# A change to a kernel

A Trainium2 kernel in raw Bass. Each change is traced through the code before it is run; then its result is given, and at the end why.

## The inputs

From the reference program:

~~~python
D_MODEL = 1024
BATCH = 1
SEQ = 2048
DEPTH = 1
EXPAND = 2
D_MIX = EXPAND * D_MODEL
D_CONV = D_MIX // 2
D_GMLP = D_MIX - D_CONV
CONV_GROUPS = 8
CONV_GROUP_DIM = D_CONV // CONV_GROUPS
GMLP_HEADS = 8
GMLP_HEAD_DIM = D_GMLP // GMLP_HEADS
CONV_WIDTH = 31
CONV_HALF = CONV_WIDTH // 2
CHUNK = 128
EPS = 1e-6
D_IN = 3 * D_CONV + 3 * D_GMLP
SPLITS = (D_CONV, 2 * D_CONV, 3 * D_CONV, 3 * D_CONV + D_GMLP, 3 * D_CONV + 2 * D_GMLP)
_first_inputs = first_inputs
_narrow_inputs = first_inputs
D_MIX_2 = D_MODEL
HYENA_WIDTH = D_MIX_2 // 2
POOL_WIDTH = D_MIX_2 - HYENA_WIDTH
HYENA_ORDER = 2
N_DIRECTIONS = 2
SHORT_CONV = 3
FILTER_EMB = 33
FILTER_BANDS = (FILTER_EMB - 1) // 2
FILTER_HIDDEN = 64
FAST_DECAY_PCT = 0.3
SLOW_DECAY_PCT = 1.5
DECAY_TARGET = 1e-2
POOL_WINDOWS = (2, 4, 8, 16)
POOL_GROUP = POOL_WIDTH // len(POOL_WINDOWS)
HYENA_IN = (HYENA_ORDER + 1) * HYENA_WIDTH
PROJ_WIDTH = HYENA_IN + HYENA_WIDTH + 2 * POOL_WIDTH
GRID_W = 64
ATT_HEADS = 8
def setup_inputs(seed=0):
    out = dict(first_inputs(seed))
    for name, value in second_inputs(seed + 1).items():
        if name != "x":
            out[name + "_2"] = value
    for name, value in third_inputs(seed + 2).items():
        if name != "x":
            out[name + "_3"] = value
    return out
def setup_inputs(seed=0):
    import zlib
    import numpy as np
    out = dict(_drawn_inputs(seed))
    spreads = {}
    factors = {'b_out_3': 8.0}
    for name, (base, spread) in spreads.items():
        noise = np.random.default_rng([zlib.crc32(name.encode()), seed]).standard_normal(out[name].shape)
        drawn = base * np.exp(spread * noise) if base else spread * noise
        out[name] = __import__('jax').numpy.asarray(drawn.astype(out[name].dtype))
    for name, factor in factors.items():
        out[name] = (out[name] * factor).astype(out[name].dtype)
    return out
~~~

## The kernel

This version passes the check below. Parts that the changes do not touch are left out, as marked.

~~~python
import math
from contextlib import ExitStack
import numpy as np
import concourse.bass as bass
from concourse import mybir
F32 = mybir.dt.float32
F32R = mybir.dt.float32r
ACT = mybir.ActivationFunctionType
ALU = mybir.AluOpType
AXX = mybir.AxisListType.X
S_LEN = 2048
D = 1024
# ... lines 13 to 19 left out
        self.c, self.sem, self.step, self.n, self.at = c, sem, step, n, {}
    def up(self, ev):
        self.n[0] += self.step
        if self.c.counting:
            assert ev not in self.at, ev
            self.at[ev] = self.n[0]
        assert self.at[ev] == self.n[0], ev
        return self.sem, self.step
# ... lines 28 to 32 left out
        return self.sem, max(self.at.values(), default=0)
class Count:
    def wait_ge(self, sem, value):
        return self
    def then_inc(self, sem, value):
        return self
# ... lines 39 to 45 left out
        self.c, self.banks = c, banks
        self.restart()
        self.bank, self.before = {}, {}
# ... lines 49 to 53 left out
        self.before[key] = self.held.get(b)
        self.held[b] = key
        self.bank[key] = b
# ... lines 57 to 59 left out
def make_context(nc, ctx, A):
    c = K()
    c.nc, c.A, c.counting = nc, A, True
# ... lines 63 to 78 left out
    c.banks = Banks(c, c.P)
# ... lines 80 to 85 left out
    def view(name, off, *dims, r=False):
        n = 1
        for d in dims:
            n *= d
        assert off + n <= c.NF, (name, off, dims)
        v = nc.alloc_sbuf_tensor_at(name, [128, n], F32R if r else F32, offset=base + 4 * off, align_bytes=4)[:, :]
        if len(dims) == 2:
            return v.rearrange("p (a b) -> p a b", b=dims[1])
        if len(dims) == 3:
            return v.rearrange("p (a b c) -> p a b c", b=dims[1], c=dims[2])
        return v
    c.view = view
    c.ident = view("ident", take(128), 128)
# ... lines 99 to 101 left out
    c.pcol = view("pcol", take(512), 4, 128)
    c.base = c.top
    c.R0 = 1330
    c.R1 = c.R0 + 16384
    c.R2 = c.R0 + 32768
    c.HH = [view(f"hh{tb}", c.R0 + 8192 * tb, 8, 512, r=True) for tb in range(4)]
    c.HL = [view(f"hl{tb}", c.R0 + 8192 * tb + 4096, 8, 512, r=True) for tb in range(4)]
# ... lines 109 to 113 left out
    c.by_act, c.by_dve = sig("bank_read_by_act"), sig("bank_read_by_dve")
# ... lines 115 to 123 left out
    return c.by_act[key] if key in c.by_act.at else c.by_dve[key]
def take_bank(e, c, key, banks=None):
    banks = banks or c.banks
    p = banks.take(key)
    before = banks.before[key]
    if before is not None:
        e.wait_ge(*emptied(c, before))
    return p
# ... lines 132 to 134 left out
class Stream:
# ... lines 136 to 139 left out
        self.todo, at = [], 0
# ... lines 141 to 144 left out
    def load(self, e, n):
        c = self.c
        if n >= len(self.tiles):
            return
        if n >= 2:
            e.wait_ge(*c.w_lo[self.blk, n - 2])
        dram, col = self.tiles[n]
        e.dma_start(self.raw[:, n % 2, :].rearrange("p (k n) -> p k n", k=8),
                    dram[:, col:col + 128].rearrange("(k p) n -> p k n", p=128)).then_inc(*c.w_raw[n % 2].up((self.blk, n)))
# ... lines 154 to 156 left out
    def high(self, e, n):
        c = self.c
        e.wait_ge(*c.w_raw[n % 2][self.blk, n])
        e.activation(self.H[:, n % self.ring, 0:1024], self.raw[:, n % 2, :], ACT.Copy).then_inc(*c.w_hi.up((self.blk, n)))
# ... lines 161 to 165 left out
    def cols(self, e, p, n, tb, pieces=range(8)):
# ... lines 167 to 173 left out
    def rows(self, e, out, n, i):
        c, s = self.c, n % self.ring
        tb, j = i // 4, (i % 4) * 128
# ... lines 177 to 184 left out
def out_half(e, c, p, KT, yh, yl, WO, h, before=None):
# ... lines 186 to 197 left out
def transform_constants():
# ... lines 199 to 217 left out
    wa = np.zeros((128, 2, 128))
    wb = np.zeros((128, 2, 128))
    for e in range(2):
        wa[e::2, e, :] = wk[:64]
        wb[:, e, e::2] = wai
    k["k_wa"] = wa.reshape(128, 256)
# ... lines 224 to 228 left out
    for b in range(32):
        for q in range(2):
            j = 2 * b + q
            re, im = slice(64 * q, 64 * q + 32), slice(64 * q + 32, 64 * q + 64)
            if j:
                th = TWO_PI * ((n2 * (j + 128 * k2)) % 4096) / 4096
                cs, sn = np.cos(th), np.sin(th)
                wx[re, b, 0, q], wx[im, b, 0, q] = cs, sn
                wx[re, b, 1, q], wx[im, b, 1, q] = -sn, cs
                wi[0, q, :, b, q, 0, :], wi[1, q, :, b, q, 0, :] = cs.T, -sn.T
                wi[0, q, :, b, q, 1, :], wi[1, q, :, b, q, 1, :] = sn.T, cs.T
# ... lines 240 to 256 left out
    L = S_LEN
# ... lines 258 to 264 left out
    tb = np.stack([2048 - n - 32 * i for n in range(32)])
# ... lines 266 to 273 left out
    for g, w in enumerate((2, 4, 8, 16)):
# ... lines 275 to 282 left out
def window_constants():
    win = np.zeros((2, 4, 16, 3, 32), np.float32)
    rwin = np.zeros((2, 4, 16, 12), np.float32)
    for pat, (q0, k0) in enumerate(((0, 0), (16, 8), (48, 32))):
# ... lines 287 to 297 left out
PROWS1 = [("c", 8), ("norm_g", 8), ("conv_b", 8), ("conv_ln_g", 8), ("conv_ln_b", 8), ("pre_norm_g_2", 8),
          ("conv_b_2", 12), ("pool_scale_2", 4), ("norm_h_g_2", 4), ("norm_p_g_2", 4), ("conv_w_2", 36)]
PROWS2 = [("b_in_3", 36), ("hg_norm_gain_3", 4), ("lb_fwd_logits_3", 8), ("lb_bwd_logits_3", 8),
          ("b_ada", 24), ("sg_ln_g", 8), ("sg_ln_b", 8)]
def flat_rows(a):
    while len(a.shape) > 1:
        letters = " ".join("abcd"[:len(a.shape)])
        a = a.rearrange(f"{letters} -> ({letters})")
    return a.rearrange("(r p) -> r p", p=128)
def param_cols(c):
    cols = {}
    for tile, table in enumerate((PROWS1, PROWS2)):
        at = 0
        for name, n in table:
            cols[name] = (tile, at, n)
            at += n
    def col(name):
        t, a, n = cols[name]
        return c.pcol[:, t, a:a + n]
    def convw(j, ch):
        r = j * 8 + ch
        return c.pcol[:, 2 + r // 124, r % 124:r % 124 + 1]
    c.cols, c.col, c.convw = cols, col, convw
def b1_layout(c):
    L = c.b1 = K()
    R0, R2, view, take = c.R0, c.R2, c.view, c.take
    param_cols(c)
# ... lines 325 to 331 stand in the diff
    tiles = [(w_in, col * 128) for ch in range(8) for col in (8 + ch, ch, 16 + ch, 40 + ch, 24 + ch)] + \
            [(w_in, 4096 + g * 128) for g in range(8)]
    L.W = Stream(c, 1, R2, 4, tiles, lambda n: 2 if n > 40 and n % 2 else 1)
    L.srow = view("ada_row", R2 + 8192, 2048)
    L.grow, L.brow = view("gate_row_sb", R2 + 10240, 1024), view("gate_bias", R2 + 11264, 1024)
    L.tmp = view("ht_tmp", R2 + 6144, 4, 512)
    L.junk = view("b1_junk", R2 + 6144, 1024)
    L.praw = view("par_raw", R2 + 8192, 4, 128)
    o = R2 + 10240
    L.AP = [view("conv_in0", o, 2080), view("conv_in1", o + 2080, 2080)]
    L.CV = view("conv_acc", o + 4160, 2048)
    L.sgt = view("b1_sig", o + 6208, 2, 512)
    L.ost = view("b1_ost", o + 7232, 2, 512)
    L.bst = view("v_stats", take(384), 16, 24)
    L.mv, L.rs = view("v_mv", take(32), 16, 2), view("v_rs", take(16), 16)
    L.s2 = view("x1_ss", take(32), 2, 16)
    L.WO = view("wo1", R0, 16, 2048, r=True)
    L.woraw = view("wo1_raw", R2 + 12288, 4, 1024)
    L.LD = view("o1_ld", R2, 4, 1024)
    L.BT, L.wsT = view("sg_bias", R2 + 4096, 8, 128), view("w_s_t", R2 + 5120, 8, 128)
    L.fg, L.gate = view("final_g", R2 + 6144, 1024), view("gate_b", R2 + 7168, 1024)
    p = [R2 + 8192, R2 + 12288]
    L.yh = [view(f"o1_yh{q}", p[q], 2, 1024, r=True) for q in range(2)]
    L.yl = [view(f"o1_yl{q}", p[q] + 2048, 2, 1024, r=True) for q in range(2)]
    L.sq = [view(f"o1_sq{q}", p[q] + 1024, 1024) for q in range(2)]
    L.red = [view(f"o1_red{q}", p[q] + 3072, 256) for q in range(2)]
    L.mu = [view(f"o1_mu{q}", p[q] + 3328, 128) for q in range(2)]
    L.rsd = [view(f"o1_rsd{q}", p[q] + 3456, 128) for q in range(2)]
    L.X, L.CB = view("o1_x", R2 + 16384, 1024), [L.LD[:, 0, :], view("o1_conv", R2 + 17408, 1024)]
    L.T = [view(f"o1_t{q}", p[q], 1024) for q in range(2)] * 8
    L.T[15] = L.CB[1]
    L.sq0 = view("o1_sq_first", p[0] + 2048, 1024)
    L.GR = c.nc.dram_tensor("gate_row", (1024,), F32, kind="Internal").ap()
    L.VR = c.nc.dram_tensor("v_rows", (S_LEN, D), F32, kind="Internal").ap()
    L.slots, n = [], 0
    for ch in range(8):
        L.slots += [("w", n), ("w", n + 1)]
        for tb in range(4):
# ... lines 370 to 374 left out
        for tb in range(4):
# ... lines 376 to 381 left out
    L.conv, jobs = {}, []
    for at, s in enumerate(L.slots):
        many = {"glu": 4, "a": 4, "gate": 4, "bg": 2, "u": 2, "v": 6, "conv": 62}.get(s[0], 0)
        L.conv[at], jobs = jobs[:many], jobs[many:]
        if s[0] == "conv":
            jobs = [(s[1], h, j) for h in range(2) for j in range(31)]
    L.conv_rest = jobs
    L.ostr, L.sgr, L.sg_user = {}, {}, {}
# ... lines 390 to 397 left out
    L.ost_at = {n: s for s, n in L.ostr.items()}
    sig, dsig = c.sig, c.dsig
    L.par_zero, L.par_ld, L.par_tr = sig("par_zero"), dsig("par_ld"), sig("par_turned")
    L.x_ld = [dsig(f"x_ld{q}") for q in range(4)]
    L.ost_out = [dsig(f"b1_out{q}", L.x_ld[q]) for q in range(2)]
    L.wa_ld = [dsig(f"w_ada_ld{q}") for q in range(2)]
    L.brow_ld = dsig("gate_bias_ld")
    L.stat, L.scaled = sig("b1_row_stats"), sig("b1_rows_scaled")
    L.ada, L.ms_done = sig("ada_done"), sig("ada_shift_scale")
    L.gate_st = dsig("gate_row_st")
    L.pads = sig("conv_pads")
    L.conv_step = sig("conv_step")
    L.cv_out = [dsig(f"conv_out{h}") for h in range(2)]
    L.ws_ld = [dsig(f"w_scale_ld{q}", s) for q, s in enumerate(L.wa_ld + [L.brow_ld, L.gate_st])]
    L.bn = sig("v_stats_done")
    L.wo_ld = [dsig(f"wo_ld{r}") for r in range(4)]
    L.wo_hi, L.wo_lo_dve, L.wo_lo_pool = sig("wo_hi"), sig("wo_lo_dve"), sig("wo_lo_pool")
    c.wo_ld, c.wo_hi, c.wo_lo_dve, c.wo_lo_pool = L.wo_ld, L.wo_hi, L.wo_lo_dve, L.wo_lo_pool
    L.mv_done, L.o_ld, L.c_ld = sig("v_mean_var"), [dsig(f"o1_ld{q}") for q in range(4)], dsig("o1_const_ld")
    L.o_act, L.o_dve, L.o_pool, L.o_pe = sig("o1_act"), sig("o1_dve"), sig("o1_pool"), sig("o1_pe")
    L.x_in = [dsig(f"x_in{q}", s) for q, s in enumerate(L.cv_out + L.o_ld[2:4])]
    L.cv_ld = [L.o_ld[0], dsig("o1_conv_ld", L.brow_ld)]
    L.xin, L.x1_st = dsig("o1_x_ld"), dsig("x1_st")
def b1_sp(e, c):
    L, A = c.b1, c.A
# ... lines 423 to 435 stand in the diff
            if j == 30:
                e.wait_ge(*L.conv_step[ch, h, 30])
                e.dma_start(c.Y[ch][:, h * 1024:(h + 1) * 1024], L.CV[:, h * 1024:(h + 1) * 1024]) \
                    .then_inc(*L.cv_out[h].up(ch))
    for at, s in enumerate(L.slots):
        if s[0] == "w":
            for n in L.W.todo[s[1]]:
                L.W.load(e, n + 2)
# ... lines 444 to 448 left out
        if s[0] == "v" and s[2] == 3 and s[3] % 4 == 2:
# ... lines 450 to 456 left out
            if i == 2:
                e.wait_ge(*c.proj[1, 44, ("v", 14)])
                e.wait_ge(*c.w_lo[1, 47])
                e.wait_ge(*L.ada["gate", 7])
# ... lines 461 to 470 left out
def b1_gate_part(e, c, q):
    L = c.b1
# ... lines 473 to 476 left out
    if q >= 2:
        e.wait_ge(*L.ada["gate", q - 2])
    e.dma_start(L.wg[q % 2], c.A["w_ada"][0][:, 2048 + 128 * q:2176 + 128 * q].rearrange("(k p) n -> p k n", p=128)).then_inc(*L.wa_ld[q % 2].up(q))
def b1_wo_load(e, c, k):
    L = c.b1
# ... lines 482 to 487 left out
    L = c.b1
    e.dma_start(L.CB[i % 2].rearrange("p (k t) -> p k t", k=8), by_channels(c.Y[0:8], i)).then_inc(*L.cv_ld[i % 2].up(("conv", i)))
def b1_gate_load(e, c, i):
    L = c.b1
    e.dma_start(L.LD[:, 1, :].rearrange("p (k t) -> p k t", k=8), by_channels(c.GD[0:8], i)).then_inc(*L.o_ld[1].up(i))
def b1_v_load(e, c, i):
    L = c.b1
    e.dma_start(L.LD[:, 2, :], L.VR[i * 128:(i + 1) * 128, :]).then_inc(*L.o_ld[2].up(i))
def b1_u_load(e, c, i):
    L = c.b1
    e.dma_start(L.LD[:, 3, :].rearrange("p (k t) -> p k t", k=8), by_channels(c.Y[8:16], i)).then_inc(*L.o_ld[3].up(i))
def b1_out_sp(e, c):
    L = c.b1
# ... lines 501 to 503 left out
    for i in range(16):
        if i < 15:
# ... lines 506 to 509 left out
            if i == 14:
                c.b2.W.load(e, 0)
# ... lines 512 to 515 left out
        if i == 15:
            e.wait_ge(*L.o_dve["l0", 15])
            c.b2.W.load(e, 1)
# ... lines 519 to 528 left out
    e.wait_ge(*L.o_pe["out", 15, 1])
    for j in range(4, 8):
        x1_load(e, c, j)
def b1_projected(c):
    L = c.b1
    return [c.proj[1, 46, ("v", 14)], c.w_lo[1, 47], c.by_act["v", 46, 3, 14], L.bn[3, 14, 1], L.cv_out[0][7], L.cv_out[1][7],
            L.ost_out[0].end(), L.ost_out[1].end(), L.wo_lo_dve[1, 10], L.wo_lo_pool[1, 11]]
# ... lines 536 to 550 stand in the diff
            if i:
                e.wait_ge(*L.stat["sq", i - 1])
            e.activation(L.junk, L.rows[i], ACT.Square, accum_out=L.ss[:, i:i + 1]).then_inc(*L.stat.up(("sq", i)))
    def factors(h):
        e.wait_ge(*L.stat["sq", 8 * h + 7])
# ... lines 556 to 585 stand in the diff
    for s in L.slots:
        if s[0] == "w":
            for n in L.W.todo[s[1]]:
                if n < 2:
                    continue
                if n == 2:
                    e.wait_ge(*c.ht_lo_dve[1, 30])
                    e.wait_ge(*c.ht_lo_pool[1, 31])
                if n == 3:
                    e.wait_ge(*L.ada["rows"])
                L.W.free(e, n, lambda m: (m, 3) if m < 40 else (m - m % 2, ("v", 14)))
                L.W.high(e, n)
# ... lines 598 to 606 left out
        elif s[0] in ("gate", "v"):
# ... lines 608 to 615 left out
            else:
# ... lines 617 to 619 left out
                e.activation(L.ost[:, r % 2, :], c.banks[s][:, :], ACT.Copy).then_inc(*c.by_act.up(s))
# ... lines 621 to 636 left out
    L = c.b1
    if r >= 2:
        e.wait_ge(*L.ost_out[r % 2][1, r - 2])
        before = L.ost_at[r - 2]
        if before[0] == "v":
            e.wait_ge(*L.bn[before[2], before[3], 1])
def b1_wo_high(e, c, k):
    L = c.b1
    e.wait_ge(*L.wo_ld[k % 4][1, k])
    e.activation(L.WO[:, k, 0:1024], L.woraw[:, k % 4, :], ACT.Copy).then_inc(*L.wo_hi.up((1, k)))
def b1_first_act(e, c, i):
    L, A = c.b1, c.A
# ... lines 649 to 653 left out
    elif i == 4:
        for g in range(2):
            e.wait_ge(*L.o_pe["wsT", g])
            e.activation(L.wsT[:, 4 * g:4 * g + 4, :].rearrange("p a b -> p (a b)"), c.banks["wsT", g][:, :], ACT.Copy) \
# ... lines 658 to 665 left out
    L, q = c.b1, i % 2
# ... lines 667 to 676 left out
    L, q = c.b1, i % 2
# ... lines 678 to 687 left out
def b1_out_act(e, c):
    L, A = c.b1, c.A
    for s in b1_projected(c):
        e.wait_ge(*s)
    def high(i):
        q = i % 2
        e.wait_ge(*L.o_pool["u", i])
        e.activation(L.yh[q][:, 1, :], L.LD[:, 3, :], ACT.Copy).then_inc(*L.o_act.up(("h1", i)))
        e.wait_ge(*L.o_dve["w", i])
        if i >= 2:
            e.wait_ge(*L.o_act["x1sq", i - 2])
        e.activation(L.yh[q][:, 0, :], L.CB[q], ACT.Copy).then_inc(*L.o_act.up(("h0", i)))
# ... lines 700 to 702 left out
        e.activation(T, L.X, ACT.Square, accum_out=s).then_inc(*L.o_act.up(("xsq", i)))
# ... lines 704 to 707 left out
        e.activation(T, L.X, ACT.Square, accum_out=L.s2[:, 1, i:i + 1]).then_inc(*L.o_act.up(("x1sq", i)))
    high(0)
# ... lines 710 to 716 left out
    for i in range(16):
        if i < 15:
            b1_squares(e, c, i + 1)
        else:
            e.wait_ge(*L.o_pool["l1", 15])
            c.b2.W.high(e, 0)
# ... lines 723 to 726 left out
        if i < 15:
            b1_norm_act(e, c, i + 1)
            high(i + 1)
    e.wait_ge(*c.by_dve["sp", 15, 1])
    c.b2.W.high(e, 1)
    for n in range(8):
        x1_high(e, c, n)
    result(15)
def b1_dve(e, c):
    L, col = c.b1, c.col
    e.memset(c.ones, 1.0).then_inc(*c.const_ms.up("ones"))
# ... lines 738 to 745 stand in the diff
            e.tensor_scalar(L.rows[i], L.rows[i], L.rstd[:, i:i + 1], None, ALU.mult).then_inc(*L.scaled.up(i))
    def turned(tb):
        for n in range(8 * tb + 1, 8 * tb + 8, 2):
            e.wait_ge(*c.rows_tr[1, n])
# ... lines 750 to 766 stand in the diff
        if n == 24:
            e.wait_ge(*c.rows_tr[1, 31])
        e.tensor_tensor(c.HL[tb][:, k, :], L.tmp[:, n % 4, :], c.HH[tb][:, k, :], ALU.subtract) \
            .then_inc(*c.ht_lo_dve.up((1, n)))
    for tb in range(4):
        for k in range(8):
            n = 8 * tb + k
# ... lines 774 to 796 left out
    for at, s in enumerate(L.slots):
# ... lines 798 to 813 left out
        elif s[0] == "v":
            kind, n, g, i = s
            r = L.ostr[s]
            if (g == 2 and i) or (g == 3 and i == 0):
# ... lines 818 to 820 left out
                e.wait_ge(*L.ada["gate", q])
# ... lines 822 to 834 left out
    L = c.b1
# ... lines 836 to 838 left out
    L = c.b1
# ... lines 840 to 858 left out
    L, q = c.b1, i % 2
# ... lines 860 to 877 left out
    L, q = c.b1, i % 2
# ... lines 879 to 904 left out
    L = c.b1
# ... lines 906 to 946 left out
def b1_pool(e, c):
    L = c.b1
    for n in range(2):
        L.W.low(e, n)
    for tb in range(4):
# ... lines 952 to 958 left out
    for q, (a, b) in enumerate(((0, 15), (2063, 2080))):
        for h in range(2):
            e.memset(L.AP[h][:, a:b], 0.0).then_inc(*L.pads.up(2 * q + h))
    for s in L.slots:
        if s[0] == "w":
            for n in L.W.todo[s[1]]:
                if n >= 2:
                    L.W.low(e, n)
# ... lines 967 to 980 left out
    for i in range(16):
# ... lines 982 to 984 left out
        else:
            for n in range(2):
                c.b2.W.low(e, n)
# ... lines 988 to 991 left out
    L = c.b1
    vb, ug = L.LD[:, 2, :], L.LD[:, 3, :]
    e.wait_ge(*c.by_dve["sp", i, 1])
    e.wait_ge(*L.o_ld[3][i])
    e.tensor_tensor(ug, ug, vb, ALU.mult).then_inc(*L.o_pool.up(("u", i)))
def b1_pe(e, c):
# ... lines 998 to 1034 stand in the diff
            yield k
    for s in L.slots:
        if s[0] in ("glu", "a", "gate", "bg", "u"):
            kind, n, ch, tb = s
            p = take_bank(e, c, s)
            e.wait_ge(*c.w_lo[1, n])
            L.W.cols(e, p, n, tb, pieces(tb) if n == 0 else range(8)).then_inc(*c.proj.up((1, n, tb)))
        elif s[0] == "v":
            kind, n, g, i = s
            p = take_bank(e, c, s)
            e.wait_ge(*c.w_lo[1, n + 1])
            L.W.rows(e, p[:, 0:256], n, i)
            L.W.rows(e, p[:, 256:512], n, i + 1).then_inc(*c.proj.up((1, n, ("v", i))))
# ... lines 1048 to 1053 left out
    for i in range(15):
# ... lines 1055 to 1064 left out
        for h in range(2):
            p = take_bank(e, c, ("out", 1, i, h))
# ... lines 1067 to 1072 left out
def b1_last_out(e, c):
    L = c.b1
    yh, yl, WO = L.yh[1], L.yl[1], L.WO
    p = [take_bank(e, c, ("out", 1, 15, h)) for h in range(2)]
# ... lines 1077 to 1094 left out
def b1_gate_row(e, c, q):
    L = c.b1
    p = take_bank(e, c, ("gate", q))
    e.wait_ge(*L.wa_ld[q % 2][q])
    for k in range(8):
        t = e.matmul(p[0:1, 0:128], L.cs[:, k:k + 1], L.wg[q % 2][:, k, :], start=k == 0, stop=k == 7)
    t.then_inc(*L.ada.up(("gate", q)))
def b1_first_pe(e, c, i):
    L = c.b1
    if i == 4:
        e.wait_ge(*L.c_ld["ws"])
        wsr = L.X.rearrange("p (a b) -> p a b", b=128)
        for g in range(2):
            p = take_bank(e, c, ("wsT", g))
            for j in range(4):
                t = e.transpose(p[:, j * 128:(j + 1) * 128], wsr[:, 4 * g + j, :], c.ident)
            t.then_inc(*L.o_pe.up(("wsT", g)))
    elif i == 6:
        for g in range(2):
            p = take_bank(e, c, ("sum", g))
# ... lines 1115 to 1118 left out
def b1_means(e, c, i):
    L = c.b1
    p = take_bank(e, c, ("st", i))
# ... lines 1122 to 1124 left out
    for g in range(2):
        p = take_bank(e, c, ("sp", i, g))
# ... lines 1127 to 1130 left out
def x1_load(e, c, i):
# ... lines 1132 to 1134 left out
    e.dma_start(c.b2.rows[:, i % 8, :], c.X1[i * 128:(i + 1) * 128, :]).then_inc(*c.row_ld[i % 8].up((2, i)))
def x1_scaled(e, c, i):
    L = c.b2
    e.wait_ge(*c.row_ld[i % 8][2, i])
    e.wait_ge(*c.b1.o_act["rstd2a" if i < 12 else "rstd2", 1])
    e.tensor_scalar(L.rows[:, i % 8, :], L.rows[:, i % 8, :], c.rstd2[:, i:i + 1], None, ALU.mult).then_inc(*L.scaled.up(i))
def x1_turn(e, c, n):
    L, tb, k = c.b2, n // 8, n % 8
    p = take_bank(e, c, ("ht", 2, n))
    for j in range(4):
        if k == 0:
            e.wait_ge(*L.scaled[4 * tb + j])
        t = e.transpose(p[:, j * 128:(j + 1) * 128], L.rows[:, (4 * tb + j) % 8, k * 128:(k + 1) * 128], c.ident)
    t.then_inc(*c.rows_tr.up((2, n)))
def x1_high(e, c, n):
    tb, k, pre = n // 8, n % 8, c.col("pre_norm_g_2")
    e.wait_ge(*c.rows_tr[2, n])
    e.activation(c.HH[tb][:, k, :], c.banks["ht", 2, n][:, :], ACT.Copy, scale=pre[:, k:k + 1]).then_inc(*c.ht_hi.up((2, n)))
def x1_low(e, c, n):
    tb, k, pre = n // 8, n % 8, c.col("pre_norm_g_2")
# ... lines 1155 to 1157 left out
def b2_layout(c):
    L = c.b2 = K()
    R0, R2, view, sig, dsig = c.R0, c.R2, c.view, c.sig, c.dsig
# ... lines 1161 to 1163 left out
    L.W = Stream(c, 2, R2, 3, [(w_in, q * 128) for q in cols], lambda n: 1)
    o = R2 + 8192
    L.rows = view("b2_rows", o, 8, 1024)
    L.B = [view(f"b2_b{i}", o + 2064 * i, 2064) for i in range(4)]
    L.ost = view("b2_ost", o + 8256, 4, 512)
    L.ec = view("edge_counts", o + 10304, 4, 16)
    at_pw = c.take(512)
    L.pw = view("pool_w", at_pw, 4, 128)
    L.WF, L.Z, L.H = view("mlp_w", o + 8256, 3, 128), view("mlp_z", o + 8640, 512), view("mlp_h", o + 9152, 512)
    L.V, L.Q, L.fc = view("mlp_v", o + 9664, 512), view("mlp_q", at_pw, 512), view("mlp_fc", o + 10304, 8)
    L.GG = c.nc.dram_tensor("filter_hidden", (128, S_LEN), F32, kind="Internal").ap()
    L.slots = []
# ... lines 1176 to 1192 left out
    for q in range(12):
# ... lines 1194 to 1198 left out
        if q:
            L.slots.append(("turn", q - 1))
        L.slots.append(("taps", q))
    L.slots.append(("turn", 11))
    L.ostr = {}
# ... lines 1204 to 1207 left out
    L.pw_ld, L.ec_ld = dsig("pool_w_ld", B.wa_ld[0]), dsig("edge_ld", B.wa_ld[1])
    L.scaled = sig("b2_rows_scaled", B.scaled)
    L.pads, L.pool_step, L.taps = sig("b2_pads", B.pads), sig("pool_step"), sig("taps")
    L.mixed, L.turned = sig("pool_mixed", B.par_tr), sig("time_turned")
    L.st_out = dsig("time_out", B.cv_out[0])
    L.zero, L.m_ld, L.z_ld0, L.g_st = sig("mlp_zero"), dsig("mlp_ld"), dsig("mlp_z_ld", B.wa_ld[0]), dsig("hidden_st", B.par_ld)
    L.mlp_pe, L.mlp_dve, L.mlp_act = sig("mlp_pe"), sig("mlp_dve"), sig("mlp_act")
    L.TT, L.ST = L.B[2][:, 0:2048], L.B[3][:, 0:2048]
    o = R0 + 49929
    at_w = [R0, R0 + 2048, R0 + 4096, R0 + 30720, R0 + 32768, R0 + 34816, R0 + 10240, R0 + 12288]
    L.WO, L.woraw = [view(f"wo2_{k}", a, 2048, r=True) for k, a in enumerate(at_w)], [view(f"wo2_raw{k}", a, 2048) for k, a in enumerate(at_w)]
    L.ZT, L.YP = [view("y2_z0", R0 + 14336, 2, 2048), view("y2_z1", R0 + 22528, 2, 2048)], [view("y2_p0", R0 + 36864, 2, 2048), view("y2_p1", R0 + 6144, 2, 2048)]
    L.UT = [view("y2_u0", R0 + 18432, 2, 2048), view("y2_u1", R0 + 43008, 2, 2048)]
    L.yh, L.yl = [view(f"o2_yh{q}", R0 + 26624 + 2048 * q, 1024, r=True) for q in range(2)], [view(f"o2_yl{q}", R0 + 27648 + 2048 * q, 1024, r=True) for q in range(2)]
    L.yg, L.T, L.junk = view("o2_gated", R0 + 40960, 512), view("o2_t", R0 + 41472, 1024), view("o2_junk", R0 + 42496, 512)
    L.sq, L.pg = view("o2_sq", R0 + 47104, 1024), view("post_g", R0 + 48128, 1024)
    L.X = view("o2_x", R0 + 49152, 2, 1024)
    L.sm = view("o2_sum", c.base, 2, 128)
    L.st = view("o2_st", c.take(16), 2, 8)
    L.hb, L.tb, L.sb = Banks(c, [(c.P[0], c.P[1]), (c.P[2], c.P[3]), (c.P[4], c.P[5])]), Banks(c, [c.P[6]]), Banks(c, [c.P[7]])
    L.o_act, L.o_dve, L.o_pool, L.o_pe = sig("o2_act"), sig("o2_dve"), sig("o2_pool"), sig("o2_pe")
def o2_signals(c):
    L, B, H = c.b2, c.b1, c.hy
    dsig = c.dsig
    L.wo_ld = [dsig(f"wo2_ld{k}", s) for k, s in enumerate(c.wo_ld + B.o_ld)]
# ... lines 1233 to 1239 left out
def mlp_loads(c):
    L, A = c.b2, c.A
    out = []
    for h in range(2):
# ... lines 1244 to 1246 left out
        for q, nm in enumerate(("filt_freq_2", "filt_b1_2", "filt_b2_2", "filt_b3_2")):
            out.append((L.fc[64 * h:64 * h + 64, q:q + 1], A[nm].rearrange("l n -> n l")))
    return out
def b2_sp(e, c):
    L, A = c.b2, c.A
    for s in L.slots:
        if s[0] == "w":
            for n in L.W.todo[s[1]]:
                L.W.load(e, n + 2)
# ... lines 1256 to 1277 left out
        elif s[0] == "turn":
            n = s[1]
            e.wait_ge(*c.by_act["turn", n, 3])
# ... lines 1281 to 1297 left out
def b2_act(e, c):
    L, B = c.b2, c.b1
    for s in L.slots:
# ... lines 1301 to 1307 left out
        elif s[0] == "u":
# ... lines 1309 to 1315 left out
            e.activation(L.B[g % 2][:, 8 + tb * 512:8 + (tb + 1) * 512], c.banks[s][:, :], ACT.Copy).then_inc(*c.by_act.up(s))
# ... lines 1317 to 1331 left out
        elif s[0] == "p":
# ... lines 1333 to 1336 left out
            e.activation(L.B[q % 2][:, 1 + tb * 512:1 + (tb + 1) * 512], c.banks[s][:, :], ACT.Copy).then_inc(*c.by_act.up(s))
# ... lines 1338 to 1355 left out
        elif s[0] == "turn":
# ... lines 1357 to 1359 left out
            for jg in range(4):
                e.wait_ge(*L.turned[n, jg] if jg < 3 else L.turned[n])
                e.activation(L.ST[:, 512 * jg:512 * jg + 512], c.banks["turn", n, jg][:, :], ACT.Copy).then_inc(*c.by_act.up(("turn", n, jg)))
            if n == 11:
                hy_big_load(e, c, False)
def b2_dve(e, c):
# ... lines 1366 to 1378 left out
    for s in L.slots:
# ... lines 1380 to 1431 left out
        elif s[0] == "taps":
# ... lines 1433 to 1435 left out
            if n:
                e.wait_ge(*L.turned[n - 1])
# ... lines 1438 to 1467 left out
def b2_pe(e, c):
# ... lines 1469 to 1473 left out
    for s in L.slots:
        if s[0] in ("u", "zh", "p", "zp"):
# ... lines 1476 to 1481 left out
            L.W.cols(e, p, n, tb, range(8) if n else pieces(tb)).then_inc(*c.proj.up((2, n, tb)))
# ... lines 1483 to 1496 left out
        elif s[0] == "turn":
# ... lines 1498 to 1501 left out
            for jg in range(4):
# ... lines 1503 to 1506 left out
                t.then_inc(*L.turned.up((n, jg) if jg < 3 else n))
JOBS = [(0, 0), (0, 1), (1, 0), (1, 1), (0, 2), (0, 3), (1, 2), (1, 3)]
def hy_layout(c):
# ... lines 1510 to 1520 left out
    high = [view(f"hy_dec{4 + q}", al(512), 512) for q in range(4)]
# ... lines 1522 to 1529 left out
    L.SH = [c.nc.dram_tensor(f"sh{i}", (32, 128, 128), F32, kind="Internal").ap() for i in range(3)]
# ... lines 1531 to 1577 left out
def hy_decay(e, c, i, groups):
    L = c.hy
    cs = slice(JOBS[i][1] * 128, (JOBS[i][1] + 1) * 128)
# ... lines 1581 to 1600 left out
def hy_sp(e, c):
# ... lines 1602 to 1628 left out
    for i in range(8):
# ... lines 1630 to 1652 left out
        rows = L.SH[2].rearrange("b q n -> (b q) n").rearrange("(p m) n -> p m n", m=32)
        for g in range(4):
            e.dma_start(L.T2[:, 8 * g:8 * g + 8, :], rows[:, 8 * g:8 * g + 8, :]).then_inc(*L.b_ld[g].up(i))
# ... lines 1656 to 1666 left out
def hy_act(e, c):
# ... lines 1668 to 1680 left out
    def phase(name, i):
        od, ch = JOBS[i]
        cs = slice(ch * 128, (ch + 1) * 128)
        if name == "kgen":
            ak_free(i, "kgen")
            for g in range(8):
                e.wait_ge(*L.pe["wk", i, g])
                e.activation(flat(L.AK[:, 4 * g:4 * g + 4, :]), c.banks["wk", i, g][:, :], ACT.Copy).then_inc(*c.by_act.up(("wk", i, g)))
            rows = L.SH[0].rearrange("b q n -> (b q) n").rearrange("(p m) n -> p m n", m=32)
# ... lines 1690 to 1692 left out
            for g in range(4):
                e.wait_ge(*c.by_act["wk", i, 2 * g + 1])
                e.dma_start(rows[:, 8 * g:8 * g + 8, :], L.AK[:, 8 * g:8 * g + 8, :]).then_inc(*L.k_st.up((i, g)))
# ... lines 1696 to 1699 left out
        elif name == "da":
            if i:
                e.wait_ge(*L.a_st[i - 1, 3])
            rows = L.SH[1].rearrange("b q n -> (b q) n").rearrange("(p m) n -> p m n", m=32)
            for g in range(8):
                n2 = 4 * g
                e.wait_ge(*L.pe["da", i, g // 4, g % 4])
                e.activation(flat(L.AD[:, n2:n2 + 4, :]), c.banks["da", i, g // 4, g % 4][:, :], ACT.Copy).then_inc(*c.by_act.up(("da", i, g // 4, g % 4)))
                if g % 2:
# ... lines 1709 to 1712 left out
                    e.dma_start(rows[:, n2 - 4:n2 + 4, :], L.AD[:, n2 - 4:n2 + 4, :]).then_inc(*L.a_st.up((i, g // 2)))
            if i == 0:
                hy_decay(e, c, 1, range(8))
        elif name == "kspec":
            for g in range(1, 8, 2):
# ... lines 1718 to 1721 left out
                for h in range(2):
                    hs = slice(64 * h, 64 * h + 64)
                    e.activation(flat(L.KR[hs, ks, :]), p[0:64, :], ACT.Copy).then_inc(*L.kr.up((i, g, "re", h)))
                    done = c.by_act.up(("ks", i, g)) if h else L.kr.up((i, g, "im", h))
                    e.activation(flat(L.KI[hs, ks, :]), p[64:128, :], ACT.Copy, scale=-1.0 if h else 1.0).then_inc(*done)
        elif name == "binv":
            ak_free(i, "binv")
            for g in range(8):
                e.wait_ge(*L.pe["binv", i, g])
                e.activation(flat(L.AK[:, 4 * g:4 * g + 4, :]), c.banks["bi", i, g][:, :], ACT.Copy).then_inc(*c.by_act.up(("bi", i, g)))
# ... lines 1732 to 1807 left out
def hy_filter(e, c, i):
    L = c.hy
    od, ch = JOBS[i]
    cs = slice(ch * 128, (ch + 1) * 128)
# ... lines 1812 to 1819 left out
def hy_pe(e, c):
    L = c.hy
    def phase(name, i):
        od, ch = JOBS[i]
        cs = slice(ch * 128, (ch + 1) * 128)
# ... lines 1825 to 1914 left out
def o2_sp(e, c):
# ... lines 1916 to 1931 left out
    for i in range(16):
# ... lines 1933 to 1936 left out
        if i == 13:
            e.wait_ge(*L.o_pe["turn", 15])
# ... lines 1939 to 1941 left out
def o2_act(e, c):
    L = c.b2
    for k in range(8):
        e.wait_ge(*L.wo_ld[k][k])
        e.activation(L.WO[k][:, 0:1024], L.woraw[k][:, 1024:2048], ACT.Copy, scale=o2_gain(c, k)).then_inc(*c.wo_hi.up((2, k)))
    def pooled(i, part):
# ... lines 1948 to 1957 left out
        for r in range(2):
# ... lines 1959 to 1961 left out
            e.activation(to[:, hs].rearrange("p (k n) -> p k n", k=2), y, ACT.Copy if part == "hi" else ACT.Square).then_inc(*L.o_act.up((part, i, 1 + r)))
    def gated(i, part):
        if part == "hi":
            e.wait_ge(*c.by_dve["turn2", i])
            e.activation(L.yh[i % 2][:, 0:512], L.yg, ACT.Copy).then_inc(*L.o_act.up(("hi", i, 0)))
# ... lines 1967 to 2005 left out
def o2_dve(e, c):
    L = c.b2
    def gate(i):
# ... lines 2009 to 2012 left out
        for r in range(2):
# ... lines 2014 to 2016 left out
            if r == 0:
                e.wait_ge(*L.o_pe["turn", i])
# ... lines 2019 to 2094 left out
def o2_pe(e, c):
    L = c.b2
    def turn(i):
        p = take_bank(e, c, ("turn2", i), L.tb)
        for q in range(4):
            t = e.transpose(p[:, q * 128:(q + 1) * 128], L.UT[q // 2][:, q % 2, i * 128:(i + 1) * 128], c.ident)
        t.then_inc(*L.o_pe.up(("turn", i)))
# ... lines 2102 to 2137 left out
def b3_layout(c):
    L = c.b3 = K()
    view, sig, dsig, R0 = c.view, c.sig, c.dsig, c.R0
# ... lines 2141 to 2408 left out
def w3_load(e, c, n):
# ... lines 2410 to 2418 left out
    else:
        at = L.first_with[L.tiles[n][2]]
        e.wait_ge(*L.w_st[at % 4][at])
        e.dma_start(L.W[:, s, :].bitcast(F32), L.WD[at]).then_inc(*L.w_ld[n % 4].up(n))
def w3_store(e, c, n):
    L = c.b3
    e.wait_ge(*L.lo[n])
    e.dma_start(L.WD[n], L.W[:, w3_slot(n), :].bitcast(F32)).then_inc(*L.w_st[n % 4].up(n))
def w3_ready(L, n):
    return L.lo[n] if n < 36 else L.w_ld[n % 4][n]
def w3_high(e, c, n):
    L, s = c.b3, w3_slot(n)
    e.wait_ge(*L.w_ld[n % 4][n])
    e.activation(L.W[:, s, 0:1024], L.Wraw[:, s, 1024:2048], ACT.Copy).then_inc(*L.hi.up(n))
def w3_low(e, c, n):
    L, s = c.b3, w3_slot(n)
    e.wait_ge(*L.hi[n])
    e.tensor_tensor(L.W[:, s, 1024:2048], L.Wraw[:, s, 1024:2048], L.W[:, s, 0:1024], ALU.subtract).then_inc(*L.lo.up(n))
# ... lines 2437 to 2467 left out
def b3_sp(e, c):
# ... lines 2469 to 2513 left out
    def visit_values(v, g):
        pr, groups, g0, g1 = L.visits[v]
        s, cs = v % 2, slice(pr * 128, (pr + 1) * 128)
# ... lines 2517 to 2671 left out
def b3_act(e, c):
# ... lines 2673 to 2717 left out
    for s in L.order:
# ... lines 2719 to 2721 left out
        elif k == "turn_x":
            i = s[1]
            for g in range(2):
# ... lines 2725 to 2727 left out
                e.activation(L.HH[:, 4 * g:4 * g + 4, 128 * (i % 4):128 * (i % 4) + 128], v3(x2_bank(L, i, g)[:, :], 128), ACT.Copy).then_inc(*L.h_hi.up((i, g)))
# ... lines 2729 to 2741 left out
        elif k == "prod":
# ... lines 2743 to 2746 left out
            e.activation(L.AT[:, n % 2, :], L.ra["prod", n][:, 0:256], ACT.Copy).then_inc(*L.r_act.up((n, "at")))
        elif k == "state":
            n = s[1]
            if L.units[n][2]:
# ... lines 2751 to 2753 left out
                e.activation(L.KVS[:, n % 2, :], L.rb["kv", n][:, 256:512], ACT.Copy).then_inc(*c.by_act.up(("kv", n)))
        elif k == "out":
            n = s[1]
            tb, hd, d, h = L.units[n]
            if d and h:
# ... lines 2759 to 2762 left out
                e.activation(L.O[:, b % 2, :], L.ob["o", b][:, :], ACT.Copy).then_inc(*c.by_act.up(("o", b)))
# ... lines 2764 to 2768 left out
        elif k == "turn":
            m = s[1]
            w = 128 * len(step_bias(L, m)[1])
            e.wait_ge(*L.a_pe["turn", m])
            if m >= 3:
                e.wait_ge(*L.a_pe["val", m - 3])
            e.activation(L.PT[:, m % 3, 0:w], L.ab["turn", m][:, 0:w], ACT.Copy).then_inc(*c.by_act.up(("turn", m)))
        elif k == "wo_split":
            for q in range(s[1], s[1] + 4):
                e.wait_ge(*L.wo_ld[q % 4]["wo", q])
                e.activation(L.WO[:, q, 0:1024], L.WOraw[:, q, 1024:2048], ACT.Copy).then_inc(*L.wo_hi.up(q))
# ... lines 2780 to 2794 left out
        elif k == "y_split":
# ... lines 2796 to 2798 left out
            e.activation(L.Y2[b][:, 0:1024], L.Y2raw[b][:, 1024:2048], ACT.Copy).then_inc(*L.o_act.up(("hi", i)))
# ... lines 2800 to 2808 left out
def b3_dve(e, c):
# ... lines 2810 to 2938 left out
    for s in L.order:
# ... lines 2940 to 2978 left out
        elif k == "qk":
# ... lines 2980 to 2984 left out
            if m >= 4:
                e.wait_ge(*L.a_pe["turn", m - 4])
# ... lines 2987 to 3105 left out
def b3_pe(e, c):
# ... lines 3107 to 3195 left out
    def values(m):
# ... lines 3197 to 3200 left out
        e.wait_ge(*c.by_act["turn", m])
# ... lines 3202 to 3211 left out
    for s in L.order:
# ... lines 3213 to 3240 left out
        elif k == "turn":
# ... lines 3242 to 3246 left out
            t.then_inc(*L.a_pe.up(("turn", m)))
# ... lines 3248 to 3375 left out
~~~

## The check

Each version is built for the chip and then run in the instruction-level simulator with its race detector on. The run must end, and the outputs must be finite and agree with the reference within bounds. A version can fail by a data race, a semaphore race, a deadlock, NaN or inf, wrong values, a read of memory that it has not written, or a refusal by the build. The simulator fills memory that was never written with NaN and refuses most reads of bytes that still belong to an earlier tile.

## Change 1, to the kernel above

~~~diff
--- before.py
+++ after.py
@@ -325,7 +325,7 @@
     L.ss, L.rstd = view("b1_ss", take(16), 16), view("b1_rstd", take(16), 16)
     L.ms, L.cs = view("b1_ms", take(16), 16), view("b1_cs", take(8), 8)
     L.rows = [view(f"b1_x{i}", R0 + 16384 + i * 1024, 1024) for i in range(16)]
-    L.wa = view("w_ada", R0, 4, 8, 512)
+    L.wa = view("w_ada", R0, 8, 2048)
     L.xt = [view(f"x_t{tb}", o, 8, 512) for tb, o in enumerate((R2 + 10240, R2 + 14336, R0 + 16384, R0 + 24576))]
     L.wg = [view(f"w_gate{q}", R2 + 1024 * q, 8, 128) for q in range(2)]
     w_in = c.A["w_in"][0]
@@ -423,13 +423,21 @@
     e.dma_start(c.ident, A["k_ident"]).then_inc(*c.const_ld.up("ident"))
     e.dma_start(c.pair[:, :, :], A["k_pair"]).then_inc(*c.const_ld.up("pair"))
     w_ada = A["w_ada"][0]
-    for i in range(8):
+    for i in range(16):
         e.dma_start(L.rows[i], A["x"][0][i * 128:(i + 1) * 128, :]).then_inc(*L.x_in[i // 4].up(i))
-    for n in range(4):
-        e.dma_start(L.wa[:, n, :, :], w_ada[:, n * 512:(n + 1) * 512].rearrange("(k p) n -> p k n", p=128)).then_inc(*L.ws_ld[n].up(n))
-    for i in range(8, 16):
-        e.dma_start(L.rows[i], A["x"][0][i * 128:(i + 1) * 128, :]).then_inc(*L.x_in[i // 4].up(i))
-    L.W.load(e, 0)
+    e.wait_ge(*L.par_zero[0])
+    for tile, table in enumerate((PROWS1, PROWS2)):
+        at = 0
+        for name, n in table:
+            e.dma_start(L.praw[at:at + n, tile, :], flat_rows(A[name])).then_inc(*L.par_ld.up(name))
+            at += n
+    cw = A["conv_w"].rearrange("l w o (t p) -> (l w o t) p", p=128)
+    e.dma_start(L.praw[0:124, 2, :], cw[0:124, :]).then_inc(*L.par_ld.up("cw0"))
+    e.dma_start(L.praw[0:124, 3, :], cw[124:248, :]).then_inc(*L.par_ld.up("cw1"))
+    for q in range(4):
+        if q == 3:
+            L.W.load(e, 0)
+        e.dma_start(L.wa[:, 2 * q:2 * q + 2, :], w_ada[256 * q:256 * q + 256, 0:2048].rearrange("(k p) n -> p k n", p=128)).then_inc(*L.ws_ld[q].up(q))
     L.W.load(e, 1)
     def conv_out(steps):
         for ch, h, j in steps:
@@ -536,15 +544,6 @@
 def b1_act(e, c):
     L, A, col = c.b1, c.A, c.col
     e.wait_ge(*c.const_ms["eps"])
-    e.wait_ge(*L.par_zero[0])
-    for tile, table in enumerate((PROWS1, PROWS2)):
-        at = 0
-        for name, n in table:
-            e.dma_start(L.praw[at:at + n, tile, :], flat_rows(A[name])).then_inc(*L.par_ld.up(name))
-            at += n
-    cw = A["conv_w"].rearrange("l w o (t p) -> (l w o t) p", p=128)
-    e.dma_start(L.praw[0:124, 2, :], cw[0:124, :]).then_inc(*L.par_ld.up("cw0"))
-    e.dma_start(L.praw[0:124, 3, :], cw[124:248, :]).then_inc(*L.par_ld.up("cw1"))
     def squares(a, b):
         for i in range(a, b):
             e.wait_ge(*L.x_in[i // 4][i - i % 4 + 3])
@@ -556,30 +555,28 @@
         hs = slice(8 * h, 8 * h + 8)
         rsqrt(e, c, L.rstd[:, hs], L.ss[:, hs], 1.0 / D, L.stat, ("rstd", h))
     def ada_row(n):
-        e.wait_ge(*L.ada["mm", n])
-        e.activation(L.srow[0:1, n * 512:(n + 1) * 512], c.banks["ada", n][0:1, :], ACT.Copy).then_inc(*c.by_act.up(("ada", n)))
+        e.wait_ge(*L.ada["mm"])
+        e.activation(L.srow[0:1, n * 512:(n + 1) * 512], c.banks["ada"][32 * n:32 * n + 1, :], ACT.Copy).then_inc(*L.stat.up(("ada", n)))
     def turned(tb):
         for n in range(8 * tb, 8 * tb + 8, 2):
             e.wait_ge(*c.rows_tr[1, n])
             e.activation(L.xt[tb][:, n % 8, :], c.banks["ht", 1, n][:, :], ACT.Copy).then_inc(*c.by_act.up(("ht", 1, n)))
-    squares(0, 7)
+    squares(0, 8)
+    factors(0)
+    squares(8, 12)
+    turned(0)
     e.wait_ge(*c.by_dve["par"])
     e.activation(L.cs, col("c"), ACT.Silu).then_inc(*L.stat.up("cs"))
-    squares(7, 8)
-    factors(0)
-    ada_row(0)
-    turned(0)
-    ada_row(1)
+    squares(12, 14)
     turned(1)
-    squares(8, 13)
-    ada_row(2)
-    squares(13, 16)
+    squares(14, 16)
     factors(1)
-    ada_row(3)
-    for n in range(2):
-        L.W.high(e, n)
     turned(2)
     turned(3)
+    L.W.high(e, 0)
+    for n in range(2):
+        ada_row(n)
+    L.W.high(e, 1)
     for n in range(32):
         e.wait_ge(*L.ms_done["h", n])
         e.activation(c.HH[n // 8][:, n % 8, :], L.tmp[:, n % 4, :], ACT.Copy).then_inc(*c.ht_hi.up((1, n)))
@@ -738,8 +735,6 @@
     e.memset(c.eps, EPS).then_inc(*c.const_ms.up("eps"))
     e.memset(c.zb[:, :], 0.0).then_inc(*c.const_ms.up("zb"))
     e.memset(L.praw[:, :, :], 0.0).then_inc(*L.par_zero.up(0))
-    e.wait_ge(*L.par_tr[3])
-    e.tensor_copy(c.pcol[:, :, :].rearrange("p a b -> p (a b)"), c.banks["par"][:, :]).then_inc(*c.by_dve.up("par"))
     def scaled(h):
         e.wait_ge(*L.stat[("rstd", h), 1])
         for i in range(8 * h, 8 * h + 8):
@@ -750,17 +745,24 @@
             e.tensor_copy(L.xt[tb][:, n % 8, :], c.banks["ht", 1, n][:, :]).then_inc(*c.by_dve.up(("ht", 1, n)))
     scaled(0)
     turned(0)
+    e.wait_ge(*L.par_tr[3])
+    e.tensor_copy(c.pcol[:, :, :].rearrange("p a b -> p (a b)"), c.banks["par"][:, :]).then_inc(*c.by_dve.up("par"))
     turned(1)
     scaled(1)
+    turned(2)
+    turned(3)
     ba = col("b_ada")
+    e.wait_ge(*L.ada["mm"])
+    e.wait_ge(*L.stat["ada", 1])
+    for n in range(2, 4):
+        t = e.tensor_copy(L.srow[0:1, n * 512:(n + 1) * 512], c.banks["ada"][32 * n:32 * n + 1, :])
+    t.then_inc(*c.by_dve.up("ada"))
     e.wait_ge(*L.ada["rows"])
     e.wait_ge(*c.by_dve["par"])
     e.tensor_tensor(L.ms, c.banks["adac"][:, 0:16], ba[:, 0:16], ALU.add).then_inc(*c.by_dve.up("adac"))
     e.wait_ge(*c.by_dve["adac"])
     e.scalar_tensor_tensor(L.ms[:, 8:16], L.ms[:, 8:16], 1.0, col("norm_g"), ALU.add, ALU.mult).then_inc(*L.ms_done.up(0))
     e.wait_ge(*L.ms_done[0])
-    turned(2)
-    turned(3)
     def low(n):
         tb, k = n // 8, n % 8
         e.wait_ge(*c.ht_hi[1, n])
@@ -998,37 +1000,45 @@
     L = c.b1
     e.wait_ge(*c.const_ld["pair"])
     e.wait_ge(*c.const_ms["zb"])
-    p = take_bank(e, c, "par")
-    e.wait_ge(*L.par_ld["cw1"])
-    for t in range(4):
-        e.transpose(p[:, t * 128:(t + 1) * 128], L.praw[:, t, :], c.ident).then_inc(*L.par_tr.up(t))
-    e.wait_ge(*L.stat["cs"])
-    def ada(n):
-        p = take_bank(e, c, ("ada", n))
-        e.wait_ge(*L.ws_ld[n][n])
-        for k in range(8):
-            t = e.matmul(p[0:1, :], L.cs[:, k:k + 1], L.wa[:, n, k, :], start=k == 0, stop=k == 7)
-        t.then_inc(*L.ada.up(("mm", n)))
+    def params():
+        p = take_bank(e, c, "par")
+        e.wait_ge(*L.par_ld["cw1"])
+        for t in range(4):
+            e.transpose(p[:, t * 128:(t + 1) * 128], L.praw[:, t, :], c.ident).then_inc(*L.par_tr.up(t))
+    def ada(q):
+        p = take_bank(e, c, "ada") if q == 0 else c.banks["ada"]
+        if q == 0:
+            e.wait_ge(*L.stat["cs"])
+        e.wait_ge(*L.ws_ld[q][q])
+        for k in range(2 * q, 2 * q + 2):
+            for n in range(4):
+                t = e.matmul(p[32 * n:32 * n + 1, :], L.cs[:, k:k + 1], L.wa[:, k, n * 512:(n + 1) * 512], start=k == 0, stop=k == 7)
+        if q == 3:
+            t.then_inc(*L.ada.up("mm"))
     def turn(tb):
         e.wait_ge(*L.scaled[4 * tb + 3])
         for k in range(8):
+            if tb >= 2 and c.banks.n % 8 == c.banks.bank["ada"]:
+                c.banks.n += 1
             p = take_bank(e, c, ("ht", 1, 8 * tb + k))
             for j in range(4):
                 t = e.transpose(p[:, j * 128:(j + 1) * 128], L.rows[4 * tb + j][:, k * 128:(k + 1) * 128], c.ident)
             t.then_inc(*c.rows_tr.up((1, 8 * tb + k)))
+    turn(0)
+    params()
+    turn(1)
     ada(0)
-    turn(0)
     ada(1)
-    turn(1)
+    turn(2)
+    turn(3)
     ada(2)
     ada(3)
     pc = take_bank(e, c, "adac")
-    e.wait_ge(*c.by_act["ada", 3])
+    e.wait_ge(*L.stat["ada", 1])
+    e.wait_ge(*c.by_dve["ada"])
     for n in range(16):
         t = e.matmul(pc[:, n:n + 1], L.srow[0:1, n * 128:(n + 1) * 128], c.ones[0:1, 0:1], start=True, stop=True)
     t.then_inc(*L.ada.up("rows"))
-    turn(2)
-    turn(3)
     def pieces(tb):
         for k in range(8):
             e.wait_ge(*(c.ht_lo_pool if k % 2 else c.ht_lo_dve)[1, 8 * tb + k])
~~~

### Trace

1. The hunks in order.
- `L.wa` becomes `view("w_ada", R0, 8, 2048)`.
- SP: all 16 x rows load first, then the wait on `par_zero`, the parameter DMAs, and four `wa` loads split by K; `W.load(e, 0)` sits before the q == 3 load.
- ACT: the parameter DMAs go. `ada_row` reads `c.banks["ada"][32 * n:32 * n + 1]` for n = 0, 1 and raises `L.stat`. The order of squares, factors and turned changes.
- DVE: the `par` copy moves after `turned(0)`, `turned(2)` and `turned(3)` move up, and two copies fill `srow` for n = 2, 3 and raise `by_dve["ada"]`.
- PE: the order is turn 0, params, turn 1, ada 0, 1, turn 2, 3, ada 2, 3, adac. One bank holds four rows, and turns 2 and 3 skip that bank.

2. Space and shape of `wa`. The old view was 4·8·512 = 16384 words and the new one is 8·2048 = 16384 words, so it still ends at R0+16384, where `rows[0]` begins. Load q writes k = 2q, 2q+1 from w_ada rows 256q to 256q+255. PE reads k in `range(2 * q, 2 * q + 2)` after `L.ws_ld[q][q]`: q=0 reads k 0, 1; q=3 reads k 6, 7. Every read has its own load's wait.

3. Parameter loads on SP. DVE raises `par_zero` after its memset, with nothing before it that depends on SP. The 11 + 7 + 2 = 20 DMAs raise `par_ld` to 320, and PE waits on `cw1`, the last value, which no subset reaches. The `hidden_st` signal reuses this semaphore later; its lines are left out.

4. Can the new order deadlock? ACT does squares 0..7 and factors(0); DVE `scaled(0)` follows, and PE turn(0) waits on `scaled[3]`. ACT then does squares 8..11, which need only x DMAs, and `turned(0)`. PE params needs bank 0 back from ht 0, which ACT empties in `turned(0)`. DVE copies `par` after `turned(0)`, and ACT waits for `par` before `cs`. PE `ada(0)` needs `cs`, reached by ACT before `turned(1)`, and its bank needs ACT's `turned(1)`, whose ht 8..14 turns are issued before ada(0). `scaled(1)` needs `rstd` 1, which ACT reaches after squares(14,16), again without PE's ada. No cycle forms.

5. Banks, with the round-robin counter that `c.banks.n % 8` implies (the body of `take` is left out). ht 0..7 take n 0..7; par n 8, bank 0; ht 8..14 banks 1..7; ht 15 bank 0, waiting on `by_dve["par"]`; ada n 17, bank 1. ht 16..22 take n 18..24, banks 2..7, 0. At n 25 the remainder is 1, so n becomes 26 and ht 23 takes bank 2. ht 24..29 take banks 3..7, 0; n 33 is skipped; ht 30, 31 take banks 2, 3; adac takes n 36, bank 4, from ht 25. No transpose touches bank 1 between ada(0) and ada(3).

6. Do the four open groups destroy each other? Outputs are at partitions 0, 32, 64, 96, one per quadrant, each 512 fp32, one bank. The Trainium skill's PSUM page says that a start clears the bank only in the quadrants written, and that groups in different quadrants are independent. `start=k == 0` is issued once per n, at q = 0; the rest accumulate. The start at partition 32 leaves quadrant 0's bits alone. M is 1 and the start partitions are legal column tiles.

7. Who empties bank 1, and is there a two-engine conflict? ACT reads rows 0 and 32 after `ada["mm"]`, the increment on the last matmul, and the skill's TensorE page has matmuls complete in order. DVE waits for `L.stat["ada", 1]` before reading rows 64 and 96, so the ACT and DVE reads do not overlap. The next holder finds `ada` absent from `by_act.at` and waits `by_dve["ada"]`, which follows both ACT reads through the `stat` wait.

8. `srow` before adac. PE waits `stat["ada", 1]` and `by_dve["ada"]`. The first DVE copy carries no increment; only n = 3 does. The skill describes DVE as strict FIFO, with a next op not starting until the pipe empties when it is held. The second copy's input starts in quadrant 3 against quadrant 2 of the first, so by the VectorE page's held rule it starts only when the first has finished. Its increment covers both.

9. `srow` at R2+8192 shares bytes with `praw`. Its writers run after `ada["mm"]`, which PE issues after the four praw transposes, and the DMAs into praw were waited for by PE. `W.H` slots: the guard `n == 3` waits `ada["rows"]` and n == 2 waits for the low parts, consistent with srow and tmp under those slots; `W.high` of 0 and 1 meets neither.

10. `xt[2]` lies over rows 0..3 and `xt[3]` over rows 8..11. `turned(2)` waits for rows_tr 16 or 17, later on PE than turn(0); `turned(3)` waits for rows_tr 24 or 25, later than turn(2). ACT's squares precede `rstd` 1, which DVE waited for. Closed both ways.

11. HH[0], HL[0], HH[1], HL[1] lie over `wa`. ACT writes HH after `ms_done["h", n]`, which DVE gives after `ada["rows"]`, after every ada matmul. The low halves wait on `ht_hi`. `tmp` over `junk`: DVE has waited `stat["ada", 1]`, later on ACT than all squares.

12. DVE read-after-write on `ms` keeps both waits, `by_dve["adac"]` and `ms_done[0]`. The later bank counter is 37 instead of 38. Handover within `c.banks` is by key in `take_bank`, so the shift alone breaks nothing printed there; some of the code that uses `c.P` directly is left out.

13. Weighing: no printed access stays unordered and no wait lacks an increment. The riskiest new access is the accumulation split across other transposes, closed by the quadrant rule and the bank skip. Next is the DVE copy without an increment, closed by the held second copy. The forecast is that the version passes.

Verdict before the run: it passes the check (chance of passing: 79 in 100).

### Result

The version passed the check. It also gave the right result on a Trainium2 chip.

## Why change 1 passed

A near version deadlocked:

~~~text
DeadlockException: Deadlock detected!
simulate(): machine quiescent with 42 timeline(s) still parked — deadlock:
  core 0 I-24675: parked on SemWait { wait: SyncWait { sync_type: semaphore, id: 107, ant_name: Some("w_lo"), wait_mode: sem_ge_imm, wait_value: Some(1), wait_reg: None }, receive_overhead_ns: 0 }
  core 0 I-27773: parked on SemWait { wait: SyncWait { sync_type: semaphore, id: 112, ant_name: Some("rows_turned"), wait_mode: sem_ge_imm, wait_value: Some(25), wait_reg: None }, receive_overhead_ns: 8 }
[cut]
~~~

From that version to this one:

~~~diff
--- before.py
+++ after.py
@@ -1019,4 +1019,6 @@
         e.wait_ge(*L.scaled[4 * tb + 3])
         for k in range(8):
+            if tb >= 2 and c.banks.n % 8 == c.banks.bank["ada"]:
+                c.banks.n += 1
             p = take_bank(e, c, ("ht", 1, 8 * tb + k))
             for j in range(4):
~~~

PE now opens "ada" between turn 1 and turn 2 and closes it in `ada(3)`, after turn 3. The bank stays held across 16 transpose groups. With the printed order, "ada" is take 17, bank 1, and ht 16 to 22 use takes 18 to 24.

Take 25 for ht 23 would be bank 1 again. `take_bank` would then wait for `by_dve["ada"]`. DVE raises that only after `ada["mm"]`, which PE raises in `ada(3)`, behind the blocked transpose.

The lines `if tb >= 2 and c.banks.n % 8 == c.banks.bank["ada"]:` and `c.banks.n += 1` pass the bank over at counts 25 and 33. The near version lacks only them.

Its message fits: "rows_turned" parked at 25 is likely ACT in `turned(3)`, whose first wait is for ht 24, the 25th increment. "w_lo" at 1 is likely SP in `Stream.load` for tile 2, which waits for tile 0's low half before it refills that raw slot; `L.W.high(e, 0)` stands on ACT after `turned(3)`, so that low half never comes. The other parked timelines are cut.

The deciding rule comes from the code: an in-order queue cannot wait for an event that its own later instruction must produce. The four open rows are safe by the PSUM page, one per 32-partition quadrant, and PE's starts come only at q = 0.

The trace in hindsight. The forecast was right. Step 5 decided it: ada in bank 1, counts 25 and 33 skipped, ht 23 in bank 2, adac at count 36 in bank 4, all confirmed on recount. The trace is thin on the cause, however: step 4 closes the deadlock question without the refill of bank 1 in turns 2 and 3, and step 13 credits the skip with protecting the accumulation, never naming PE's wait on its own later matmul. Step 5's model of `take` rests on left-out lines, and the near run's parked 25 agrees with it. Step 9's claims on the W.H slots and on `W.high` of 0 and 1 rest on the left-out Stream layout; the pass supports them in the simulator, and the chip run gave the right result.

To carry over. When a PSUM bank from a round-robin allocator stays open across other takes on the same engine, count the takes until it comes round again, and check that none waits for a release which depends on that engine's later instructions.
